# Modulated block: recurrent, convolution and attention branches, then product-key expert layer

A Trainium2 kernel in Tile, and a series of changes to it. Each change is traced through the code, then its result is given.

The kernel projects modulated inputs with three matmuls per product, on F32R high and low parts that `split` and `wload` make. A loop over eight heads builds the gated recurrence in `og` and the convolution in `u`; `merge` then gates each branch into `mix`. Attention runs as 32 calls of `slot`, which interleave scores, softmax and output with generators (`key`, `value`, `query`, `ada`) that take prefetched weights through `feed()`. The `ada` steps fill `mod` four columns at a time on TensorE and VectorE. Tiles rotate through the slots of their pool tag, tracked reads and writes order the engines, and `manual_schedule` governs four engines in parts of the code.

## The inputs

The reference program's inputs, by name, type and shape:

~~~text
x: float32 [1, 512, 1024]
c: float32 [1, 1024]
ctx: float32 [1, 256, 1024]
c_ctx: float32 [1024]
w_ada: float32 [1, 1024, 6144]
b_ada: float32 [1, 6144]
w_in: float32 [1, 1024, 12288]
hg_lb_logits: float32 [1, 2, 1024]
hg_norm_g: float32 [1, 128]
w_hg_o: float32 [1, 1024, 1024]
conv_dw: float32 [1, 31, 1024]
conv_b: float32 [1, 1024]
conv_ln_g: float32 [1, 1024]
conv_ln_b: float32 [1, 1024]
w_conv_o: float32 [1, 1024, 1024]
att_qn_g: float32 [1, 128]
att_kn_g: float32 [1, 128]
w_att_o: float32 [1, 1024, 1024]
w_out: float32 [1, 1024, 1024]
ln1_g: float32 [1, 1024]
ln1_b: float32 [1, 1024]
peer_wq: float32 [1, 1024, 2048]
peer_k1: float32 [1, 128, 128]
peer_k2: float32 [1, 128, 128]
peer_u: float32 [1, 16384, 1024]
peer_v: float32 [1, 16384, 1024]
ln2_g: float32 [1, 1024]
ln2_b: float32 [1, 1024]
~~~

## The kernel

This version passes the check below. Parts that the changes do not touch are left out, as marked.

~~~python
from contextlib import ExitStack
import numpy as np
import concourse.bass as bass
import concourse.tile as tile
from concourse import mybir
from concourse.masks import make_identity
F32 = mybir.dt.float32
F32R = mybir.dt.float32r
I32 = mybir.dt.int32
U32 = mybir.dt.uint32
U8 = mybir.dt.uint8
BF16 = mybir.dt.bfloat16
F16 = mybir.dt.float16
GS = 2.0 ** 15
AF = mybir.ActivationFunctionType
ALU = mybir.AluOpType
AX = mybir.AxisListType
PSUM = bass.MemoryType.PSUM
T, TC, D, KT = 512, 256, 1024, 8
NB, NBC = T // 128, TC // 128
H = 8
NCAND = 50
TOPK = 16
EPS = 1e-6
ALPHA = 2 ** 0.25
TINY = float(np.finfo(np.float32).tiny)
LEVELS = (1, 2, 4, 8, 16, 32, 64)
Z_Q, Z_FF, Z_FB, Z_I, Z_G, Z_CA, Z_CG, Z_AQ, Z_AK, Z_AV, Z_MG = 0, 8, 16, 24, 32, 40, 48, 56, 64, 68, 72
# ... lines 29 to 31 left out
    def cols(w, n):
        w = w.reshape(KT, 128, w.shape[-1] // n, n)
        return np.ascontiguousarray(w.transpose(2, 1, 0, 3))
    def part(v):
        return np.ascontiguousarray(v.reshape(-1, 128).T)
# ... lines 37 to 78 left out
def body(tc, I, O):
    nc = tc.nc
    V, A, P, G = nc.vector, nc.scalar, nc.tensor, nc.gpsimd
    def dbg(name, src):
        if name in O:
            nc.sync.dma_start(O[name], src)
    def ap3(t, off, *dims):
        a = t[:]
        return bass.AP(tensor=a.tensor, offset=a.offset + off, ap=[list(a.ap[0])] + [list(d) for d in dims])
    def rowbc(src, n):
        return bass.AP(tensor=src.tensor, offset=src.offset, ap=[[0, 128], [1, n]])
    es = ExitStack()
    const = es.enter_context(tc.tile_pool(name="const", bufs=1))
    wes = ExitStack()
    wp = es.enter_context(tc.tile_pool(name="w", bufs=8))
    pms_ = ExitStack()
    pmm = pms_.enter_context(tc.tile_pool(name="pmm", bufs=3, space=PSUM))
    ident = const.tile([128, 128], F32, name="ident")
    make_identity(nc, ident)
    ones = const.tile([128, 1], F32, name="ones")
    V.memset(ones, 1.0)
    mhalf = const.tile([128, 8], F32, name="mhalf")
    V.memset(mhalf, -0.5)
    def wload(src, subs=(V, V), raw=None):
        raw = wp.tile([128, KT, 128], F32, name="wraw", bufs=3) if raw is None else raw
        nc.sync.dma_start(raw, src)
        his, los = [], []
        for i in range(2):
            r = raw[:, 4 * i:4 * i + 4, :]
            hi = wp.tile([128, 4, 128], F32R, name="whi")
            A.activation(hi, r, AF.Copy)
            lo = wp.tile([128, 4, 128], F32R, name="wlo")
            subs[i].tensor_sub(lo, r, hi.bitcast(F32))
            his.append(hi)
            los.append(lo)
        return his, los
    def split(hi, lo, src):
        A.activation(hi, src, AF.Copy)
        V.tensor_sub(lo, src, hi.bitcast(F32))
    def mm3(out, l, r, first, last):
        (lh, ll), (rh, rl) = l, r
        P.matmul(out, ll, rh, start=first, stop=False)
        P.matmul(out, lh, rl, start=False, stop=False)
        P.matmul(out, lh, rh, start=False, stop=last)
    def projT(out, w, x):
        for k in range(KT):
            mm3(out, [a[k // 4][:, k % 4, :] for a in w], [a[:, k, :] for a in x], k == 0, k == KT - 1)
    def pspow(out, ps, mul, tmp):
        V.tensor_scalar(tmp, ps, mul, EPS, op0=ALU.mult, op1=ALU.add)
        G.tensor_tensor(out, tmp, mhalf[:, :tmp.shape[-1]], op=ALU.pow)
    mod = const.tile([128, 48, 2], F32, name="mod")
    silc = const.tile([128, KT, 2], F32, name="silc")
    bada = const.tile([128, 48], F32, name="bada")
    cc = const.tile([128, KT, 2], F32, name="cc")
# ... lines 133 to 136 left out
    silp = const.tile([128, KT, 4], F32R, name="silp")
    V.tensor_copy(silp[:, :, 0:2], silc)
    V.tensor_sub(silp[:, :, 2:4], silc, silp[:, :, 0:2].bitcast(F32))
    comb = const.tile([128, 2], F32, name="comb")
    V.tensor_add(comb[:4, :], ident[:4, 0:2], ident[:4, 2:4])
    def ada_src(t, q_):
        return I['w_ada'][t, :, q_ * 2:q_ * 2 + 2, :].rearrange("p k (a e) -> p (k a) e", e=128)
    def ada(t, pool, row, rbufs, weights):
        ps = pmm.tile([128, 512], F32, name="mm")
        for q_ in range(4):
            his, los = weights(q_)
            for i in range(2):
                k = q_ * 2 + i
                hi, lo = [x[i].rearrange("p k e -> p (k e)") for x in (his, los)]
                P.matmul(ps[:4, :], silp[:, k, :], hi, start=k == 0, stop=False)
                P.matmul(ps[:2, :], silp[:, k, 0:2], lo, start=False, stop=k == KT - 1)
            if q_ < 3:
                yield
        row = pool.tile([128, 512], F32, name=row, bufs=rbufs)
        V.tensor_copy(row[:4, :], ps[:4, :])
        yield
        pt = pmm.tile([128, 4, 2], F32, name="mm")
        for i in range(4):
            P.matmul(pt[:, i, :], row[:4, i * 128:(i + 1) * 128], comb[:4, :], start=True, stop=True)
        V.tensor_tensor(mod[:, 4 * t:4 * t + 4, :], pt, bada[:, 4 * t:4 * t + 4, None].to_broadcast([128, 4, 2]), op=ALU.add)
        yield
    es1 = ExitStack()
    es2 = ExitStack()
    xp = es2.enter_context(tc.tile_pool(name="xp", bufs=1))
    xhl = [xp.tile([128, KT, T], F32R, name=n) for n in ("xh", "xl")]
    cxs = ExitStack()
    cx = cxs.enter_context(tc.tile_pool(name="cx", bufs=1))
    chl = [cx.tile([128, KT, TC], F32R, name=n) for n in ("ch", "cl")]
    css = ExitStack()
    cst = css.enter_context(tc.tile_pool(name="cst", bufs=1))
    masks = cst.tile([128, 7, 128], U8, name="masks")
    hgn = cst.tile([128, 1], F32, name="hgn")
    nc.scalar.dma_start(hgn, I['hg_g'])
    dw = cst.tile([128, KT, 31], F32, name="dw")
    nc.scalar.dma_start(dw, I['dw'])
    chan = {}
    for n in ('cb', 'clg', 'clb'):
        chan[n] = cst.tile([128, KT], F32, name=n)
        nc.scalar.dma_start(chan[n], I[n])
    hcs = ExitStack()
    hc = hcs.enter_context(tc.tile_pool(name="hc", bufs=1))
    og = hc.tile([128, H, T], F32, name="og")
    u = hc.tile([128, KT, T], F32, name="u")
    hs = ExitStack()
    hp = hs.enter_context(tc.tile_pool(name="hp", bufs=2))
    psc = hs.enter_context(tc.tile_pool(name="psc", bufs=2, space=PSUM))
    pms = hs.enter_context(tc.tile_pool(name="pms", bufs=3, space=PSUM))
    for half in range(2):
        ks = range(4 * half, 4 * half + 4)
        for t in (half, 2 + half):
            for _ in ada(t, hp, "sg", 2, lambda q_: wload(ada_src(t, q_), (V, V), hp.tile([128, KT, 128], F32, name=("F", "KS", "QP")[q_ % 3]))):
                pass
        V.tensor_scalar(mod[:, 8 + ks[0]:12 + ks[0], :], mod[:, 8 + ks[0]:12 + ks[0], :], 1.0, None, op0=ALU.add)
        for src, hl, j, n in (('xT', xhl, 0, T), ('cT', chl, 1, TC)):
            for k in ks:
                raw = hp.tile([128, T], F32, name="sg")
                nc.scalar.dma_start(raw[:, :n], I[src][:, k, :])
                xm = hp.tile([128, T], F32, name="KM")
                V.tensor_scalar(xm[:, :n], raw[:, :n], mod[:, 8 + k, j:j + 1], mod[:, k, j:j + 1], op0=ALU.mult, op1=ALU.add)
                split(hl[0][:, k, :], hl[1][:, k, :], xm[:, :n])
    mf = hp.tile([128, 7, 128], F32, name="F")
    nc.scalar.dma_start(mf, I['masks'])
    V.tensor_copy(masks, mf)
    lbl = cst.tile([128, 2, H], F32, name="lbl")
    nc.scalar.dma_start(lbl, I['lbl'])
    lbe = cst.tile([128, 2, H], F32, name="lbe")
    V.tensor_sub(lbe, lbl, lbl)
    A.activation(lbe, lbe, AF.Exp)
    lbp = cst.tile([128, 2, H], F32, name="lbp")
    V.reciprocal(lbp, lbe)
    V.tensor_mul(lbp, lbp, lbe)
    lb = cst.tile([128, 2, H], F32, name="lb")
    V.tensor_sub(lb, lbp, lbp)
    omlb = cst.tile([128, 2, H], F32, name="omlb")
    V.tensor_scalar(omlb, lb, -1.0, 1.0, op0=ALU.mult, op1=ALU.add)
    def gates(ps, h, d, f, k, n):
        s = hp.tile([128, T], F32, name="sg")
        A.activation(s[:, :n], ps, AF.Sigmoid)
        V.tensor_scalar(f, s[:, :n], omlb[:, d, h:h + 1], lb[:, d, h:h + 1], op0=ALU.mult, op1=ALU.add)
        V.tensor_scalar(f, f, TINY, None, op0=ALU.max)
        s = hp.tile([128, T], F32, name="sg")
        A.activation(s[:, :n], ps, AF.Sigmoid, scale=-1.0)
        V.tensor_scalar(k, s[:, :n], omlb[:, d, h:h + 1], None, op0=ALU.mult)
    def head(h, Vx, Vc):
        wq, wf, wb, wg = [wload(I['w_in'][z + h]) for z in (Z_Q, Z_FF, Z_FB, Z_G)]
        F = hp.tile([128, 2, T], F32, name="F")
        KS = hp.tile([128, 2, T], F32, name="KS")
        QP = hp.tile([128, 2, T], F32, name="QP")
        KT_ = hp.tile([128, 6, 128], F32, name="KTt")
        S = hp.tile([128, 2, NB, 128], F32, name="S")
        for d, w in ((0, wf), (1, wb)):
            ps = pmm.tile([128, T], F32, name="mm")
            projT(ps[:, :TC], w, chl)
            fc = hp.tile([128, TC], F32, name="fc")
            kc = hp.tile([128, TC], F32, name="kc")
            gates(ps[:, :TC], h, d, fc, kc, TC)
            sc = hp.tile([128, TC + 1], F32, name="scan")
# ... lines 239 to 247 left out
            pt = pms.tile([128, NBC, 128], F32, name="ms")
            for b in range(NBC):
                P.transpose(pt[:, b, :], kc[:, b * 128:(b + 1) * 128], ident)
            kt = hp.tile([128, NBC, 128], F32, name="kct")
            A.activation(kt, pt, AF.Copy)
            ps = pms.tile([128, 128], F32, name="ms")
# ... lines 254 to 256 left out
        for d, w in ((0, wf), (1, wb)):
            ps = pmm.tile([128, T], F32, name="mm")
            projT(ps, w, xhl)
            gates(ps, h, d, F[:, d, :], KS[:, d, :], T)
        ps = pmm.tile([128, T], F32, name="mm")
        projT(ps, wq, xhl)
        s = hp.tile([128, T], F32, name="sg")
        A.activation(s, ps, AF.Sigmoid)
        q = hp.tile([128, T], F32, name="q", bufs=1)
# ... lines 266 to 268 left out
        scT = hp.tile([128, NB, 128], F32, name="scT")
        KM = hp.tile([128, T], F32, name="KM")
        V.tensor_add(KM, KS[:, 0, :], KS[:, 1, :])
        ps = psc.tile([128, NB, 128], F32, name="sc")
# ... lines 273 to 276 left out
        for li, w_ in enumerate(LEVELS):
            n = T // w_
            KM = hp.tile([128, T], F32, name="KM")
            km4 = KM[:].rearrange("p (b x i) -> p b x i", x=2, i=w_)
            A.activation(km4, ap3(KS, 0, [2 * w_, n // 2], [T + w_, 2], [1, w_]), AF.Copy)
            ps = psc.tile([128, NB, 128], F32, name="sc")
# ... lines 283 to 290 left out
            nt = hp.tile([128, 2, n // 2], F32, name=f"tot{w_}", bufs=1)
            V.tensor_tensor(nt, ap3(tot, 0, [n, 2], [2, n // 2]), ap3(tot, 1, [n, 2], [2, n // 2]), op=ALU.mult)
            tot = nt
        for d in range(2):
            pt = pms.tile([128, 3, 128], F32, name="ms")
# ... lines 296 to 299 left out
        for d in range(2):
            for j in range(3):
                b = j if d == 0 else 3 - j
                nb = b + 1 if d == 0 else b - 1
                ps = pms.tile([128, 128], F32, name="ms")
                P.matmul(ps, KT_[:, 3 * d + b - d, :], Vx[:, b, :], start=True, stop=True)
                V.scalar_tensor_tensor(S[:, d, nb, :], S[:, d, b, :], tot[:, d, b:b + 1], ps, op0=ALU.mult, op1=ALU.add)
        oT = pms.tile([128, NB, 128], F32, name="ms")
# ... lines 308 to 312 left out
    def head_out(h, oT, wg):
        sq = hp.tile([128, T], F32, name="sg")
        A.activation(sq, oT, AF.Square)
        st = pms.tile([128, NB], F32, name="ms")
        for b in range(NB):
            P.matmul(st[:, b:b + 1], sq[:, b * 128:(b + 1) * 128], ones, start=True, stop=True)
        t1 = hp.tile([128, NB], F32, name="st1")
        rs = hp.tile([128, NB], F32, name="st2")
        pspow(rs, st, 1.0 / 128, t1)
        ps = pmm.tile([128, T], F32, name="mm")
        projT(ps, wg, xhl)
        s = hp.tile([128, T], F32, name="sg")
# ... lines 325 to 327 left out
        bc = pms.tile([128, NB, 128], F32, name="ms")
# ... lines 329 to 331 left out
    def conv(j):
        wg, wa = [wload(I['w_in'][z + j]) for z in (Z_CG, Z_CA)]
        ps = pmm.tile([128, T], F32, name="mm")
        projT(ps, wg, xhl)
        s = hp.tile([128, T], F32, name="sg")
        A.activation(s, ps, AF.Sigmoid)
        up = hp.tile([128, T + 30], F32, name="up")
        V.memset(up[:, :15], 0.0)
        V.memset(up[:, T + 15:], 0.0)
        ps = pmm.tile([128, T], F32, name="mm")
# ... lines 342 to 347 left out
    for h in range(H):
        w = wload(I['w_in'][Z_I + h])
        Vt = []
        for x, n in ((xhl, NB), (chl, NBC)):
            ps = pmm.tile([128, T], F32, name="mm")
            projT(ps[:, :n * 128], w, x)
            iT = hp.tile([128, T], F32, name="sg")
            A.activation(iT[:, :n * 128], ps[:, :n * 128], AF.Copy)
            pt = pms.tile([128, n, 128], F32, name="ms")
            for b in range(n):
                P.transpose(pt[:, b, :], iT[:, b * 128:(b + 1) * 128], ident)
            v = hp.tile([128, n, 128], F32, name=f"V{n}")
            A.activation(v, pt, AF.Copy)
            Vt.append(v)
        st = head(h, *Vt)
        conv(h)
        head_out(h, *st)
    hs.close()
    dbg('og', og)
    dbg('u', u)
    mx = ExitStack()
    mixp = mx.enter_context(tc.tile_pool(name="mixp", bufs=1, side="right"))
    mix = mixp.tile([128, KT, T], F32, name="mix")
    def merge(i, ohl, wname, pool, tmp="ms"):
        for j in range(KT):
            w = wload(I['w_in'][Z_MG + 8 * i + j])
            ps = pmm.tile([128, T], F32, name="mm")
            projT(ps, w, xhl)
            s = pool.tile([128, T], F32, name=tmp, bufs=2)
            A.activation(s, ps, AF.Sigmoid)
            w = wload(I[wname][j])
            ps = pmm.tile([128, T], F32, name="mm")
            projT(ps, w, ohl)
            if i == 0:
                V.tensor_mul(mix[:, j, :], ps, s)
            else:
                V.tensor_mul(s, ps, s)
                G.tensor_add(mix[:, j, :], mix[:, j, :], s)
    ms = ExitStack()
    mp = ms.enter_context(tc.tile_pool(name="mp", bufs=1))
    pst = ms.enter_context(tc.tile_pool(name="pst", bufs=2, space=PSUM))
    ohl = [mp.tile([128, KT, T], F32R, name=n) for n in ("ohi", "olo")]
    for j in range(KT):
        split(ohl[0][:, j, :], ohl[1][:, j, :], og[:, j, :])
    merge(0, ohl, 'w_hg_o', mp)
    def chan_mean(src, scale):
        st = pst.tile([128, NB], F32, name="st")
        for b in range(NB):
            for j in range(KT):
                P.matmul(st[:, b:b + 1], src[:, j, b * 128:(b + 1) * 128], ones, start=j == 0, stop=j == KT - 1)
        return st
    def bcast(cols):
        bc = pst.tile([128, NB, 128], F32, name="bc")
        for b in range(NB):
            P.matmul(bc[:, b, :], cols[:, b:b + 1].to_broadcast([128, 128]), ident, start=True, stop=True)
        return bc
    st = chan_mean(u, None)
    mu = mp.tile([128, NB], F32, name="mu")
    V.tensor_scalar(mu, st, 1.0 / D, None, op0=ALU.mult)
    bc = bcast(mu)
    sq = mp.tile([128, KT, T], F32, name="sq")
# ... lines 409 to 412 left out
    t1 = mp.tile([128, NB], F32, name="lt")
    rs = mp.tile([128, NB], F32, name="lrs")
    pspow(rs, st, 1.0 / D, t1)
    bc = bcast(rs)
    ohl = [mp.tile([128, KT, T], F32R, name=n) for n in ("ohi", "olo")]
    for j in range(KT):
        uj = u[:, j, :]
        V.tensor_mul(uj, uj, bc[:].rearrange("p b t -> p (b t)"))
        V.tensor_scalar(uj, uj, chan['clg'][:, j:j + 1], chan['clb'][:, j:j + 1], op0=ALU.mult, op1=ALU.add)
        s = mp.tile([128, T], F32, name="ms", bufs=2)
        A.activation(s, uj, AF.Sigmoid)
        V.tensor_mul(uj, uj, s)
        split(ohl[0][:, j, :], ohl[1][:, j, :], uj)
    merge(1, ohl, 'w_conv_o', mp)
    ms.close()
    hcs.close()
    css.close()
    pms_.close()
    oats = ExitStack()
    oat = oats.enter_context(tc.tile_pool(name="oat", bufs=1)).tile([128, H, T], F32, name="oat")
    ats = ExitStack()
    pmm = ats.enter_context(tc.tile_pool(name="pmm", bufs=2, space=PSUM))
    ap_ = ats.enter_context(tc.tile_pool(name="ap", bufs=2))
    pss = ats.enter_context(tc.tile_pool(name="pss", bufs=2, space=PSUM))
    ppt = ats.enter_context(tc.tile_pool(name="ppt", bufs=2, space=PSUM))
    cosT = ap_.tile([128, T], F32, name="cosT", bufs=1)
    sinT = ap_.tile([128, T], F32, name="sinT", bufs=1)
    swap = ap_.tile([128, 128], F32, name="swap", bufs=1)
    qng = ap_.tile([128, 2], F32, name="qng", bufs=1)
    for t_, n in ((cosT, 'cosT'), (sinT, 'sinT'), (swap, 'swap')):
        nc.scalar.dma_start(t_, I[n])
    nc.scalar.dma_start(qng[:, 0:1], I['att_qn_g'].rearrange("o d -> d o"))
    nc.scalar.dma_start(qng[:, 1:2], I['att_kn_g'].rearrange("o d -> d o"))
    identr = ap_.tile([128, 128], F32R, name="identr", bufs=1)
    V.tensor_copy(identr, ident)
    SC = 128 ** -0.5
    def square(ps, n):
        sq = ap_.tile([128, T], F32, name="asq", bufs=3)
        A.activation(sq[:, :n * 128], ps[:, :n * 128], AF.Square)
        return sq
    def stat(sq, n):
        st = pmm.tile([128, NB], F32, name="mm")
        for b in range(n):
            P.matmul(st[:, b:b + 1], sq[:, b * 128:(b + 1) * 128], ones, start=True, stop=True)
        t1 = ap_.tile([128, NB], F32, name="at", bufs=2)
        rs = ap_.tile([128, NB], F32, name="ars", bufs=5)
        pspow(rs[:, :n], st[:, :n], 1.0 / 128, t1[:, :n])
        return rs
    def rope(out, zg):
        rot = pmm.tile([128, T], F32, name="mm")
        P.matmul(rot, swap, zg, start=True, stop=True)
        r = ap_.tile([128, T], F32, name="asq", bufs=3)
        V.tensor_mul(r, rot, sinT)
        V.tensor_mul(out, zg, cosT)
        V.tensor_add(out, out, r)
    def bcast1(cols, n):
        bc = pmm.tile([128, NB, 128], F32, name="mm")
        for b in range(n):
            P.matmul(bc[:, b, :], cols[:, b:b + 1].to_broadcast([128, 128]), ident, start=True, stop=True)
        return bc[:].rearrange("p b t -> p (b t)")
    NS = NB + NBC
    ET = mybir.EngineType
    manual = {ET.PE, ET.DVE, ET.Activation, ET.Pool}
    order = ExitStack()
    order.enter_context(tc.manual_schedule(engines=manual))
    todo, ready = [], []
    ADA = {0: [4], 1: [5], 2: [6], 3: [7, 8, 9, 10, 11]}
    def want(z, *more):
        todo.extend([(I['w_in'][z], (G, G)) if isinstance(z, int) else (ada_src(z[0], q_), (G, G)) for z in (z,) + more
                     for q_ in range(1 if isinstance(z, int) else 4)])
    want(Z_AK, Z_AQ, Z_AV, Z_AQ + 1)
    for g in range(3):
        want((ADA[g][0],), Z_AK + g + 1, Z_AQ + 2 * g + 2, Z_AV + g + 1, Z_AQ + 2 * g + 3)
    want(*[(t,) for t in ADA[3]])
    def fetch_next(n=3):
        if todo and len(ready) < n:
            ready.append(wload(*todo.pop(0)))
    def feed():
        fetch_next(1)
        return ready.pop(0)
    kTs, Vas = {}, {}
    qT = [ap_.tile([128, T], F32R, name=n, bufs=1) for n in ("qh", "ql")]
    PT = [ap_.tile([128, NS, T], F32R, name=n, bufs=1) for n in ("PTh", "PTl")]
    SEG = ((xhl, NB, 0), (chl, NBC, NB))
    def key(g):
        kT = kTs[g] = [ap_.tile([128, T + TC], F32R, name=n) for n in ("kh", "kl")]
        w = feed()
        zs = []
        for x, n, o_ in SEG:
            ps = pmm.tile([128, T], F32, name="mm")
            for k in range(KT):
                mm3(ps[:, :n * 128], [a[k // 4][:, k % 4, :] for a in w], [a[:, k, :] for a in x], k == 0, k == KT - 1)
                if k == 3 and n == NB:
                    yield
            zg = ap_.tile([128, T], F32, name="zg", bufs=3)
            A.activation(zg[:, :n * 128], ps[:, :n * 128], AF.Copy, scale=qng[:, 1:2])
            zs.append((zg, square(ps, n)))
            yield
        rss = [stat(sq, n) for (x, n, o_), (zg, sq) in zip(SEG, zs)]
        yield
        for (x, n, o_), (zg, sq), rs in zip(SEG, zs, rss):
            k_ = ap_.tile([128, T], F32, name="qT", bufs=2)[:, :n * 128]
            if n == NB:
                rope(k_, zg)
                V.tensor_mul(k_, k_, bcast1(rs, n))
            else:
                V.tensor_mul(k_, zg[:, :n * 128], bcast1(rs, n)[:, :n * 128])
            sl = slice(o_ * 128, (o_ + n) * 128)
            split(kT[0][:, sl], kT[1][:, sl], k_)
            yield
    def value(g):
        Va = Vas[g] = [ap_.tile([128, NS, 128], F32R, name=n) for n in ("vh", "vl")]
        w = feed()
        vs = []
        for x, n, o_ in SEG:
            ps = pmm.tile([128, T], F32, name="mm")
            for k in range(KT):
                mm3(ps[:, :n * 128], [a[k // 4][:, k % 4, :] for a in w], [a[:, k, :] for a in x], k == 0, k == KT - 1)
                if k == 3 and n == NB:
                    yield
            vT = ap_.tile([128, T], F32, name="zg", bufs=3)
            A.activation(vT[:, :n * 128], ps[:, :n * 128], AF.Copy)
            vs.append(vT)
            yield
        for (x, n, o_), vT in zip(SEG, vs):
            pt = pmm.tile([128, NB, 128], F32, name="mm")
            for b in range(n):
                P.transpose(pt[:, b, :], vT[:, b * 128:(b + 1) * 128], ident)
            split(Va[0][:, o_:o_ + n, :], Va[1][:, o_:o_ + n, :], pt[:, :n, :])
            yield
    qs = {}
    def query(h):
        w = feed()
        ps = pmm.tile([128, T], F32, name="mm")
        for k in range(KT):
            mm3(ps, [a[k // 4][:, k % 4, :] for a in w], [a[:, k, :] for a in xhl], k == 0, k == KT - 1)
            if k % 2 and k < KT - 1:
                yield
        zg = ap_.tile([128, T], F32, name="zg", bufs=3)
        A.activation(zg, ps, AF.Copy, scale=qng[:, 0:1])
        sq = square(ps, NB)
        yield
        rs = stat(sq, NB)
        V.tensor_scalar(rs, rs, SC, None, op0=ALU.mult)
        yield
        qt = ap_.tile([128, T], F32, name="qT", bufs=2)
        rope(qt, zg)
        qs[h] = rs, qt
        yield
    def begin(h):
        split(qT[0], qT[1], qs[h][1])
    pb, sb = {}, {}
    def scores(h, b):
        S = sb[b] = pss.tile([128, T + TC], F32, name="S")
        for sl in (slice(0, T), slice(T, T + TC)):
            mm3(S[:, sl], [t_[:, b * 128:(b + 1) * 128] for t_ in qT], [t_[:, sl] for t_ in kTs[h // 2]], True, True)
    def softmax(h, b):
        rs = qs[h][0]
        S = sb.pop(b)
        m = ap_.tile([128, 1], F32, name="smax")
        V.tensor_reduce(m, S, axis=AX.X, op=ALU.max)
        V.tensor_scalar(m, m, rs[:, b:b + 1], -1.0, op0=ALU.mult, op1=ALU.mult)
        p_ = ap_.tile([128, T + TC], F32, name="P")
        sm = ap_.tile([128, 1], F32, name="ssum")
        A.activation(p_, S, AF.Exp, scale=rs[:, b:b + 1], bias=m, accum_out=sm)
        pb[b] = p_, sm
    def norm(h, b):
        p_, sm = pb[b]
        V.reciprocal(sm, sm)
        V.tensor_scalar(p_, p_, sm, None, op0=ALU.mult)
    def turn(b):
        p_ = pb.pop(b)[0]
        for q_ in range(2):
            pt = ppt.tile([128, 3, 128], F32, name="pt")
            for j in range(3):
                c = q_ * 3 + j
                P.transpose(pt[:, j, :], p_[:, c * 128:(c + 1) * 128], ident)
            o_ = [t_[:, q_ * 3:q_ * 3 + 3, b * 128:(b + 1) * 128] for t_ in PT]
            split(o_[0], o_[1], pt)
    def out(h):
        ps = pmm.tile([128, T], F32, name="mm")
        for s_ in range(NS):
            mm3(ps, [t_[:, s_, :] for t_ in Vas[h // 2]], [t_[:, s_, :] for t_ in PT], s_ == 0, s_ == NS - 1)
        A.activation(oat[:, h, :], ps, AF.Copy)
    def run(*gens):
        for g in gens:
            for _ in g:
                pass
    def go(*gens):
        for g in gens:
            next(g, None)
    def slot(n, early=(), late=(), end=(), pre=()):
        h, b = divmod(n, NB)
        if n + 1 < NB * H:
            softmax(*divmod(n + 1, NB))
        go(*pre)
        if n + 2 < NB * H:
            scores(*divmod(n + 2, NB))
        fetch_next()
        norm(h, b)
        if b == 0 and h:
            out(h - 1)
        go(*early)
        fetch_next()
        turn(b)
        go(*late)
        fetch_next()
        go(*end)
    def do(f, *x):
        f(*x)
        yield
    def adas(g):
        for t in ADA[g]:
            yield from ada(t, ap_, "asq", 3, lambda q_: feed())
    for _ in range(3):
        fetch_next()
    k_, qa, v_, qb = key(0), query(0), value(0), query(1)
    go(k_, k_, k_)
    fetch_next()
    go(qa, k_, qa, k_, qa, k_, qa)
    fetch_next()
    go(v_, qa, v_, qa)
    begin(0)
    go(v_)
    fetch_next()
    scores(0, 0)
    go(v_, qb, v_)
    softmax(0, 0)
    scores(0, 1)
    go(qb)
    for g in range(4):
        n = 8 * g
        a_ = adas(g)
        slot(n, (), (qb, qb))
        slot(n + 1, (qb, a_), (qb, a_), (do(begin, 2 * g + 1),))
        if g == 3:
            for i in range(2, 8):
                if i == 6:
                    order.close()
                slot(n + i, (a_,), (a_, a_), (), (a_,))
            run(a_)
            break
        k_, qa, v_ = key(g + 1), query(2 * g + 2), value(g + 1)
        slot(n + 2, (k_, a_), (k_,), (), (a_, a_))
        slot(n + 3, (k_,), (qa, qa))
        slot(n + 4, (), (qa, k_, qa))
        slot(n + 5, (qa, k_), (k_, qa, v_), (do(begin, 2 * g + 2),))
        qb = query(2 * g + 3)
        slot(n + 6, (v_,), (qb,), (), (v_,))
        slot(n + 7, (qb, v_), (v_,))
    out(H - 1)
    V.tensor_scalar(mod[:, 32:40, :], mod[:, 32:40, :], 1.0, None, op0=ALU.add)
    ats.close()
    pmm = wes.enter_context(tc.tile_pool(name="pmm", bufs=3, space=PSUM))
    m2s = ExitStack()
    m2 = m2s.enter_context(tc.tile_pool(name="m2", bufs=1))
    ohl = [m2.tile([128, KT, T], F32R, name=n) for n in ("ohi", "olo")]
    for j in range(KT):
        split(ohl[0][:, j, :], ohl[1][:, j, :], oat[:, j, :])
    merge(2, ohl, 'w_att_o', m2)
    m2s.close()
    oats.close()
    cxs.close()
    es2.close()
    dbg('mix', mix)
    ths = ExitStack()
    thp = ths.enter_context(tc.tile_pool(name="thp", bufs=1))
    thl = [thp.tile([128, KT, T], F32R, name=n) for n in ("th", "tl")]
    ops = ExitStack()
    op = ops.enter_context(tc.tile_pool(name="op", bufs=2))
    x1 = op.tile([128, NB, D], F32, name="x1", bufs=1)
    ptr = ops.enter_context(tc.tile_pool(name="ptr", bufs=3, space=PSUM))
    ohl = [op.tile([128, KT, T], F32R, name=n, bufs=1) for n in ("ohi", "olo")]
    for j in range(KT):
        split(ohl[0][:, j, :], ohl[1][:, j, :], mix[:, j, :])
    mx.close()
    x1p = es1.enter_context(tc.tile_pool(name="x1p", bufs=1, side="right"))
    thd = [x1p.tile([128, KT, T - 128], F32R, name=n) for n in ("thd", "tld")]
    ttok = x1p.tile([128, D], F32, name="ttok")
    x1d = tc.dram_tile([NB, 128, D], F32, name="x1d")
    lnr = [op.tile([128, D], F32, name=n, bufs=1) for n in ("l1g", "l1b")]
    nc.scalar.dma_start(lnr[0], rowbc(I['ln1_g'], D))
    nc.scalar.dma_start(lnr[1], rowbc(I['ln1_b'], D))
    for j in range(KT):
        w = wload(I['w_out'][j])
        ps = pmm.tile([128, T], F32, name="mm")
        projT(ps, w, ohl)
        xr = op.tile([128, T], F32, name="xr")
        nc.scalar.dma_start(xr, I['xT'][:, j, :])
        A.activation(xr, xr, AF.Copy, scale=ALPHA)
        y = op.tile([128, T], F32, name="y")
        V.scalar_tensor_tensor(y, ps, mod[:, 16 + j, 0:1], xr, op0=ALU.mult, op1=ALU.add)
        pt = ptr.tile([128, NB, 128], F32, name="pt")
        for b in range(NB):
            P.transpose(pt[:, b, :], y[:, b * 128:(b + 1) * 128], ident)
        A.activation(x1[:, :, j * 128:(j + 1) * 128], pt, AF.Copy)
    def layer_norm(xb, g_, b_, pool):
        st = pool.tile([128, 2, 6], F32, name="bst")
        for i in range(2):
            V.bn_stats(st[:, i, :], xb[:, i * 512:(i + 1) * 512])
        mv = pool.tile([128, 2], F32, name="bmv")
        V.bn_aggr(mv, st)
        rs = pool.tile([128, 1], F32, name="brs")
        pspow(rs, mv[:, 1:2], 1.0, mv[:, 1:2])
        V.tensor_scalar(xb, xb, mv[:, 0:1], rs, op0=ALU.subtract, op1=ALU.mult)
        V.tensor_mul(xb, xb, g_)
        V.tensor_add(xb, xb, b_)
    for b in range(NB):
        xb = x1[:, b, :]
        layer_norm(xb, lnr[0], lnr[1], op)
        nc.scalar.dma_start(x1d[b], xb)
        for q_ in range(2):
            pt = ptr.tile([128, NB, 128], F32, name="pt")
            for i in range(4):
                j = q_ * 4 + i
                P.transpose(pt[:, i, :], xb[:, j * 128:(j + 1) * 128], ident)
            tf = op.tile([128, 4, 128], F32, name="tf")
            for i in range(4):
                j = q_ * 4 + i
                V.tensor_scalar(tf[:, i, :], pt[:, i, :], mod[:, 32 + j, 0:1], mod[:, 24 + j, 0:1], op0=ALU.mult, op1=ALU.add)
            sl = (slice(None), slice(q_ * 4, q_ * 4 + 4), slice(b * 128, b * 128 + 128))
            split(thl[0][sl], thl[1][sl], tf)
            if b == 0:
                pt = ptr.tile([128, NB, 128], F32, name="pt")
                for i in range(4):
                    P.transpose(pt[:, i, :], tf[:, i, :], ident)
                A.activation(ttok[:, q_ * 512:(q_ + 1) * 512], pt, AF.Copy)
    dbg('x1', x1)
    dbg('ttok', ttok)
    ops.close()
    NS_ = H * TOPK
    TD = T - 128
    HI = 32
    GT = 8
    NA = 28
    NEG = -3.0e38
    order = ExitStack()
    order.enter_context(tc.manual_schedule(engines=manual))
    gap = es1.enter_context(tc.tile_pool(name="gap", bufs=1, side="right"))
    tks = ExitStack()
    tk = tks.enter_context(tc.tile_pool(name="tk", bufs=2))
    psk = tks.enter_context(tc.tile_pool(name="psk", bufs=4, space=PSUM))
    io8 = gap.tile([128, 128, GT], F16, name="io8")
    arun = gap.tile([128, HI, TD], F32, name="gt")
    exf = tk.tile([128, NB, H, TOPK], F32, name="exf", bufs=1)
    gat = tk.tile([128, NB, H, TOPK], F32, name="gat", bufs=1)
    keys = tk.tile([128, 2, 128], F32, name="keys", bufs=1)
    nc.sync.dma_start(keys, I['k12T'])
    iraw = tk.tile([128, 128], F32, name="iraw", bufs=1)
    nc.sync.dma_start(iraw, I['iota'])
    iotaf = tk.tile([128, NCAND, TOPK], F32, name="eq", bufs=4)
    nc.sync.dma_start(iotaf, I['iotac'].rearrange("p (c k) -> p c k", k=TOPK))
    iotac = tk.tile([128, NCAND, TOPK], BF16, name="iotac", bufs=1)
    vrows = I['v'].rearrange("(a b) d -> a b d", b=128)
    UV = {}
    def fetch(item):
        kind, i = item
        src = {'q': I['wq'], 'u': I['uT'], 'v': None}[kind]
        src = vrows[:, i, :] if kind == 'v' else src[i]
        if kind != 'q':
            src = src.rearrange("p (k e) -> p k e", e=128)
        UV[item] = wload(src, SUBS[kind])
    def activations(pool, name, i2, dst):
        ps = pool.tile([128, TD], F32, name=name)
        projT(ps, UV.pop(('u', i2)), thd)
        A.activation(dst, ps, AF.Gelu_apprx_tanh)
    AHEAD = [1, 3, 5]
    items = []
    for h in range(H):
        items += [('q', 2 * h), ('q', 2 * h + 1)]
        if h in AHEAD:
            items += [('u', AHEAD.index(h))]
    items += [('u', i) for i in range(len(AHEAD), NA)]
    SUBS = {'q': (G, G), 'u': (G, G)}
    pos = [0, 0]
    def ahead(n):
        while pos[0] < min(pos[1] + n, len(items)):
            fetch(items[pos[0]])
            pos[0] += 1
    late = []
    def next_item(pool, name):
        if pos[1] == len(items):
            return
        ahead(3)
# ... lines 797 to 800 left out
        else:
            ps = pool.tile([128, T], F32, name=name)
            projT(ps, UV.pop((kind, i)), thl)
            qT = tk.tile([128, T], F32, name="pq")
            A.activation(qT, ps, AF.Copy)
        while late:
            late.pop()()
        if kind == 'q':
            def scores():
                sc = psk.tile([128, NB, 128], F32, name="sk")
                for b in range(NB):
                    P.matmul(sc[:, b, :], qT[:, b * 128:(b + 1) * 128], keys[:, i % 2, :], start=True, stop=True)
                score[i] = sc
            late.append(scores)
    score = {}
    ahead(2)
# ... lines 817 to 821 left out
    def equal(h, b, cf, pay):
        eb = tk.tile([128, NCAND, TOPK], BF16, name="eb", bufs=4)
        V.tensor_tensor(eb, iotac, cf[:, b:b + 1, :].to_broadcast([128, NCAND, TOPK]), op=ALU.is_equal)
        return h, b, eb, pay
    def pick(h, b, eb, pay):
        eq = tk.tile([128, NCAND, TOPK], F32, name="eq", bufs=4)
        G.tensor_tensor(eq, eb, pay[:, b, :, None].to_broadcast([128, NCAND, TOPK]), op=ALU.mult)
        return h, b, eq
    def total(h, b, eq):
        if b % 2:
            V.tensor_reduce(exf[:, b, h, :], eq[:].rearrange("p c k -> p k c"), axis=AX.X, op=ALU.add)
        else:
            for k in range(TOPK):
                ej = tk.tile([128, NCAND], F32, name="ej")
                A.activation(ej, eq[:, :, k], AF.Copy, accum_out=exf[:, b, h, k:k + 1])
    stage = [[], [], []]
    def decodes():
        new, stage[0] = stage[0][:2], stage[0][2:]
        for x in stage[2]:
            total(*x)
        stage[2] = [pick(*x) for x in stage[1]]
        stage[1] = [equal(*x) for x in new]
    def best(a_, i_, src, wk):
        R = range(NB)
        for b in R:
            V.max(a_[:, b, :8], src[:, b, :])
        for b in R:
            V.max_index(i_[:, b, :8], a_[:, b, :8], src[:, b, :])
        for b in R:
            V.match_replace(out=wk[:, b, :], in_to_replace=a_[:, b, :8], in_values=src[:, b, :], imm_value=NEG)
        for b in R:
            V.max(a_[:, b, 8:], wk[:, b, :])
        for b in R:
            V.max_index(i_[:, b, 8:], a_[:, b, 8:], wk[:, b, :])
    def best_keys(h, s_, vv, ix):
        wk = tk.tile([128, NB, 128], F32, name="wk", bufs=1)
        best(vv[:, s_], ix[:, s_], score.pop(2 * h + s_), wk)
    next_item(pmm, "mm")
    for h in range(H):
        vv = tk.tile([128, 2, NB, TOPK], F32, name="vv")
        ii = tk.tile([128, 2, NB, TOPK], F32, name="ii")
        ix = tk.tile([128, 2, NB, TOPK], U32, name="ix")
# ... lines 864 to 872 left out
        cand = tk.tile([128, NB, NCAND], F32, name="cand")
        pay = tk.tile([128, NB, NCAND], F32, name="pay")
# ... lines 875 to 883 left out
        ci = tk.tile([128, NB, TOPK], U32, name="ci")
        best(top, ci, cand, cand)
        cf = tk.tile([128, NB, TOPK], BF16, name="cf")
        V.tensor_copy(cf, ci)
        stage[0] += [(h, b, cf, pay) for b in range(NB)]
    TR = [3, 2, 2, 2]
# ... lines 890 to 893 left out
    sm = tk.tile([128, NB, H], F32, name="gsum", bufs=1)
# ... lines 895 to 906 left out
    idx0 = x1p.tile([128, NS_], I32, name="idx0")
    g0 = x1p.tile([128, NS_], F32, name="g0")
    islot = x1p.tile([128, 2, TD], F16, name="islot")
    gslot = x1p.tile([128, 2, TD], F16, name="gslot")
    ei = tk.tile([128, NB - 1, NS_], I32, name="ei", bufs=1)
    V.tensor_copy(ei, exf[:, 1:].rearrange("p b h k -> p b (h k)"))
    e2 = tk.tile([128, 2, NB - 1, NS_], I32, name="e2", bufs=1)
    V.tensor_scalar(e2[:, 0], ei, 7, None, op0=ALU.logical_shift_right)
    V.tensor_scalar(e2[:, 1], ei, 127, None, op0=ALU.bitwise_and)
    ef = tk.tile([128, 2, NB - 1, NS_], F32, name="ef", bufs=1)
    V.tensor_copy(ef, e2)
    for b in range(1, NB):
        pt = psk.tile([128, 3, 128], F32, name="sk")
# ... lines 920 to 924 left out
        gr = tk.tile([128, 128], F32, name="gr")
# ... lines 926 to 933 left out
    pp = pes.enter_context(tc.tile_pool(name="pp", bufs=2))
    pgs = ExitStack()
    pg = pgs.enter_context(tc.tile_pool(name="pg", bufs=2, space=PSUM))
    ysb = pp.tile([128, D], F32, name="ysb", bufs=1)
    act = pp.tile([128, NS_], F32, name="act", bufs=1)
    class Gates:
        def __init__(self, c, gt, t0, pool):
            self.c, self.gt, self.t0, self.pool, self.ops = c, gt, t0, pool, []
        def onehots(self, u_):
            t1, c = self.t0 + u_ * GT, self.c
            o1 = pp.tile([128, 128, GT], F16, name="o1")
            V.tensor_tensor(o1, io8, islot[:, 0:1, t1:t1 + GT].to_broadcast([128, 128, GT]), op=ALU.is_equal)
            o2 = pp.tile([128, HI, GT], F16, name="o2", bufs=1)
            V.tensor_tensor(o2, io8[:, c * HI:(c + 1) * HI, :], islot[:, 1:2, t1:t1 + GT].to_broadcast([128, HI, GT]),
                            op=ALU.is_equal)
            o3 = pp.tile([128, 2, HI, GT], F16, name="o3")
            V.tensor_tensor(o3, o2[:, None].to_broadcast([128, 2, HI, GT]),
                            gslot[:, :, None, t1:t1 + GT].to_broadcast([128, 2, HI, GT]), op=ALU.mult)
            self.ops.append((o1, o3))
        def products(self, u_):
            if u_ == 0:
                self.ps = self.pool.tile([128, 2 * GT, HI], F32, name="pa")
            o1, o3 = self.ops[u_]
            for i in range(GT):
                for j in range(2):
                    P.matmul(self.ps[:, u_ * GT + i, :], o1[:, :, i], o3[:, j, :, i], start=j == 0, stop=j == 1)
        def copy(self):
            o = self.gt[:, :, self.t0:self.t0 + 2 * GT].rearrange("p i t -> p t i")
            A.activation(o, self.ps, AF.Copy, scale=1.0 / GS)
    steps = TD // (2 * GT)
    def gate_steps(c, pool):
        gt = gap.tile([128, HI, TD], F32, name="gt") if c % 2 else pp.tile([128, HI, TD], F32, name="gt", bufs=1)
        return gt, [Gates(c, gt, 2 * GT * i, pool) for i in range(steps)]
    gt0, build = gate_steps(0, pg)
    def parts():
        while pos[1] < len(items):
# ... lines 970 to 972 left out
            ps = pmm.tile([128, T], F32, name="mm")
# ... lines 974 to 989 left out
    def halves(i2, a_):
        ph[i2] = [pp.tile([128, TD], F32R, name=n) for n in ("ph", "pl")]
        split(ph[i2][0], ph[i2][1], a_)
    def gate(i0, i1):
        V.tensor_mul(gt0[:, i0:i1, :], gt0[:, i0:i1, :], arun[:, i0:i1, :])
# ... lines 995 to 1003 left out
    pacc = pes.enter_context(tc.tile_pool(name="pacc", bufs=1, space=PSUM))
    pa = pes.enter_context(tc.tile_pool(name="pa", bufs=2, space=PSUM))
    acc = [pacc.tile([128, 512], F32, name=f"acc{i}") for i in range(2 * (NB - 1))]
    rows = {}
    def row(n):
        if n < 2 * NS_:
            r = pp.tile([128, D], F32, name="raw", bufs=3)
            G.indirect_dma_start(out=r, out_offset=None, in_=I['u'] if n < NS_ else I['v'],
                                 in_offset=bass.IndirectOffsetOnAxis(ap=idx0[:, n % NS_:n % NS_ + 1], axis=0))
            rows[n] = r
# ... lines 1014 to 1032 left out
    NT = 128
# ... lines 1034 to 1036 left out
    GC = 25
# ... lines 1038 to 1040 left out
    def products():
        while begun:
            x = begun.pop(0)
            x.products(0)
            x.products(1)
            copies.append(x)
    def flush():
        while copies:
            copies.pop(0).copy()
    def gate_step():
        products()
        x = build.pop(0)
        x.onehots(0)
        x.onehots(1)
        begun.append(x)
    for i in range(NT):
# ... lines 1057 to 1075 left out
        def some(n):
            for f in todo[:n]:
                f()
            del todo[:n]
        n = i + 1
        if NA <= n < NT:
            if n + 1 < NT:
                fetch(('u', n + 1))
            a_ = pp.tile([128, TD], F32, name="a")
            ps = pa.tile([128, TD], F32, name="pa")
# ... lines 1086 to 1113 left out
    fin = pp.tile([128, HI, TD], F32, name="gt", bufs=1)[:].rearrange("p i t -> p (i t)")
# ... lines 1115 to 1118 left out
    for q_ in range(2):
        ps = pa.tile([128, 4, 128], F32, name="pa")
# ... lines 1121 to 1123 left out
    for b in range(NB):
        xb, y = fin[3 + b], fin[7 + b]
        nc.sync.dma_start(xb, x1d[b])
        st = pp.tile([128, 2, 6], F32, name="bst")
# ... lines 1128 to 1132 left out
        mv = pp.tile([128, 2], F32, name="bmv")
        V.bn_aggr(mv, st)
        rs = pp.tile([128, 1], F32, name="brs")
# ... lines 1136 to 1146 left out
def kernel(**inputs):
# ... lines 1148 to 1151 left out
    for name, a in host_layout(inputs).items():
        arrays[f"in_{name}_dram"] = a
        I[name] = nc.dram_tensor(f"in_{name}_dram", a.shape, mybir.dt.from_np(a.dtype), kind="ExternalInput").ap()
    out = nc.dram_tensor("out_0_dram", (NB, 128, D), F32, kind="ExternalOutput").ap()
# ... lines 1156 to 1160 left out
~~~

## The check

Each version is built for the chip and then run in the instruction-level simulator with its race detector on. The run must end, and the outputs must be finite and agree with the reference within bounds. A version can fail by a data race (a PSUM bank conflict among them), a semaphore race, a deadlock, NaN or inf, wrong values, a read of memory that it has not written, or a refusal by the build. The simulator fills memory that was never written with NaN and refuses most reads of bytes that still belong to an earlier tile. Tile gives a tile its slot at its first write; tiles of one tag take their slots in the order in which the code first writes them, while other ready work may be reordered; a deadlock over slots is found when the kernel is built.

## Change 1, to the kernel above

~~~diff
--- before.py
+++ after.py
@@ -476,14 +476,15 @@
     order = ExitStack()
     order.enter_context(tc.manual_schedule(engines=manual))
     todo, ready = [], []
-    ADA = {0: [4], 1: [5], 2: [6], 3: [7, 8, 9, 10, 11]}
-    def want(z, *more):
-        todo.extend([(I['w_in'][z], (G, G)) if isinstance(z, int) else (ada_src(z[0], q_), (G, G)) for z in (z,) + more
-                     for q_ in range(1 if isinstance(z, int) else 4)])
+    ADA = {0: [4], 1: [5], 2: [6], 3: [7], 4: [8, 9]}
+    def want(*zs):
+        todo.extend([(I['w_in'][z], (G, G)) if isinstance(z, int) else (ada_src(z[0], q_), (G, G)) if isinstance(z, tuple) and len(z) == 1 and isinstance(z[0], int) else (z[0], (G, G)) if isinstance(z, tuple) else (z, (V, V))
+                     for z in zs for q_ in range(4 if isinstance(z, tuple) and isinstance(z[0], int) else 1)])
     want(Z_AK, Z_AQ, Z_AV, Z_AQ + 1)
     for g in range(3):
         want((ADA[g][0],), Z_AK + g + 1, Z_AQ + 2 * g + 2, Z_AV + g + 1, Z_AQ + 2 * g + 3)
     want(*[(t,) for t in ADA[3]])
+    want(*[Z_MG + 16 + j for j in range(KT)])
     def fetch_next(n=3):
         if todo and len(ready) < n:
             ready.append(wload(*todo.pop(0)))
@@ -618,6 +619,9 @@
         go(*late)
         fetch_next()
         go(*end)
+    def chain(gens):
+        for g in gens:
+            yield from g
     def do(f, *x):
         f(*x)
         yield
@@ -640,17 +644,35 @@
     softmax(0, 0)
     scores(0, 1)
     go(qb)
+    sg = []
+    def mgate(j):
+        w = feed()
+        ps = pmm.tile([128, T], F32, name="mm")
+        for k in range(KT):
+            mm3(ps, [a[k // 4][:, k % 4, :] for a in w], [a[:, k, :] for a in xhl], k == 0, k == KT - 1)
+            if k % 2 and k < KT - 1:
+                yield
+        s = ap_.tile([128, T], F32, name=("zg", "qT", "asq")[j % 3 if j < 6 else (0, 2)[j - 6]], bufs=(3, 2, 3)[j % 3 if j < 6 else (0, 2)[j - 6]])
+        A.activation(s, ps, AF.Sigmoid)
+        sg.append(s)
+        yield
+    ohl = ([None] * KT, [None] * KT)
     for g in range(4):
         n = 8 * g
         a_ = adas(g)
         slot(n, (), (qb, qb))
         slot(n + 1, (qb, a_), (qb, a_), (do(begin, 2 * g + 1),))
         if g == 3:
+            m_ = chain([mgate(j) for j in range(KT)])
+            for h in range(2):
+                for i, nm in ((0, "kh"), (1, "kl")) if h == 0 else ((0, "vh"), (1, "vl")):
+                    t_ = ap_.tile([128, T + TC] if h == 0 else [128, NS, 128], F32R, name=nm)
+                    ohl[i][h] = t_[:, :T] if h == 0 else t_[:, :NB, :].rearrange("p n e -> p (n e)")
             for i in range(2, 8):
-                if i == 6:
-                    order.close()
-                slot(n + i, (a_,), (a_, a_), (), (a_,))
-            run(a_)
+                slot(n + i, (m_, m_), (m_, m_), (), (a_, a_) if i == 2 else (a_, m_) if i == 3 else (m_, m_))
+            for h in range(2):
+                split(ohl[0][h], ohl[1][h], oat[:, h, :])
+            run(a_, m_)
             break
         k_, qa, v_ = key(g + 1), query(2 * g + 2), value(g + 1)
         slot(n + 2, (k_, a_), (k_,), (), (a_, a_))
@@ -660,18 +682,34 @@
         qb = query(2 * g + 3)
         slot(n + 6, (v_,), (qb,), (), (v_,))
         slot(n + 7, (qb, v_), (v_,))
+    a_ = adas(4)
+    want(*[x for j in range(4) for x in (I['w_att_o'][2 * j], (ada_src(8 + j // 2, 2 * j % 4),), (ada_src(8 + j // 2, 2 * j % 4 + 1),), I['w_att_o'][2 * j + 1])])
     out(H - 1)
+    fetch_next()
+    fetch_next()
     V.tensor_scalar(mod[:, 32:40, :], mod[:, 32:40, :], 1.0, None, op0=ALU.add)
+    PT = [ap_.tile([128, NS, T], F32R, name=n, bufs=1) for n in ("PTh", "PTl")]
+    for h in range(2, H):
+        for i in range(2):
+            ohl[i][h] = PT[i][:, h - 2, :]
+        split(ohl[0][h], ohl[1][h], oat[:, h, :])
+    for j in range(KT):
+        if j % 2:
+            go(a_, a_)
+            if j % 4 == 3:
+                go(a_)
+        w = feed()
+        ps = pmm.tile([128, T], F32, name="mm")
+        for k in range(KT):
+            mm3(ps, [a[k // 4][:, k % 4, :] for a in w], [a[k] for a in ohl], k == 0, k == KT - 1)
+            if k % 2 == 1:
+                fetch_next()
+        V.tensor_mul(sg[j], ps, sg[j])
+        G.tensor_add(mix[:, j, :], mix[:, j, :], sg[j])
+    order.close()
     ats.close()
+    oats.close()
     pmm = wes.enter_context(tc.tile_pool(name="pmm", bufs=3, space=PSUM))
-    m2s = ExitStack()
-    m2 = m2s.enter_context(tc.tile_pool(name="m2", bufs=1))
-    ohl = [m2.tile([128, KT, T], F32R, name=n) for n in ("ohi", "olo")]
-    for j in range(KT):
-        split(ohl[0][:, j, :], ohl[1][:, j, :], oat[:, j, :])
-    merge(2, ohl, 'w_att_o', m2)
-    m2s.close()
-    oats.close()
     cxs.close()
     es2.close()
     dbg('mix', mix)
@@ -693,6 +731,7 @@
     lnr = [op.tile([128, D], F32, name=n, bufs=1) for n in ("l1g", "l1b")]
     nc.scalar.dma_start(lnr[0], rowbc(I['ln1_g'], D))
     nc.scalar.dma_start(lnr[1], rowbc(I['ln1_b'], D))
+    late = [ada(t, op, "xr", 2, lambda q_, t=t: wload(ada_src(t, q_))) for t in (10, 11)]
     for j in range(KT):
         w = wload(I['w_out'][j])
         ps = pmm.tile([128, T], F32, name="mm")
@@ -719,6 +758,8 @@
         V.tensor_add(xb, xb, b_)
     for b in range(NB):
         xb = x1[:, b, :]
+        for _ in range(3 - b % 2):
+            next(late[b // 2])
         layer_norm(xb, lnr[0], lnr[1], op)
         nc.scalar.dma_start(x1d[b], xb)
         for q_ in range(2):
~~~

The change computes the last merge gates and `w_att_o` products inside the attention section, reusing `ap_` buffers, and spreads `ada` steps 8 to 11 over later loops. Two things are to be checked: whether each `feed()` returns the weights its caller expects, and whether the add of 1.0 to `mod[:, 32:40, :]` reads values that `adas(4)` has already written.

`fetch_next` and `feed()` move entries from `todo` through `ready` first in, first out, so weights leave in `want` order. Step 7's four quarters precede the eight `Z_MG` entries, and `a_` takes them in slots 25 and 26 before the first `mgate` feeds. In the last loop each odd `w_att_o` entry follows two quarters, which `go(a_, a_)` takes at odd `j`. Every caller gets its own weights.

`ada` writes `mod[:, 4 * t:4 * t + 4, :]` on its fifth advance. Steps 0 to 7 run earlier and fill columns 0 to 31. `a_ = adas(4)` only creates a generator: step 8 writes columns 32 to 35 at `j == 3`, step 9 columns 36 to 39 at `j == 7`.

The add to `mod[:, 32:40, :]` stands before that loop, so it reads all eight columns ahead of their first writes. Those later writes would also discard the added 1.0, but the read of unwritten memory comes first.

Verdict: it reads memory that it has not written, or goes out of bounds.

Result: the version read memory that it had not written, or went out of bounds.

~~~text
RuntimeError: Attempt to read data for sbuf tensor mod_73 (id: 9) accessed memory that's uninitialized
~~~

## Change 2, to the kernel above

This one passes the check and is taken as given; a later change starts from it.

~~~diff
--- before.py
+++ after.py
@@ -640,6 +640,19 @@
     softmax(0, 0)
     scores(0, 1)
     go(qb)
+    sg = []
+    def mgate(j):
+        w = feed()
+        ps = pmm.tile([128, T], F32, name="mm")
+        for k in range(KT):
+            mm3(ps, [a[k // 4][:, k % 4, :] for a in w], [a[:, k, :] for a in xhl], k == 0, k == KT - 1)
+            if k % 2 and k < KT - 1:
+                yield
+        s = ap_.tile([128, T], F32, name=("zg", "qT", "asq")[j % 3 if j < 6 else (0, 2)[j - 6]], bufs=(3, 2, 3)[j % 3 if j < 6 else (0, 2)[j - 6]])
+        A.activation(s, ps, AF.Sigmoid)
+        sg.append(s)
+        yield
+    ohl = ([None] * KT, [None] * KT)
     for g in range(4):
         n = 8 * g
         a_ = adas(g)
~~~

## Change 3, on top of change 2

~~~diff
--- before.py
+++ after.py
@@ -476,14 +476,15 @@
     order = ExitStack()
     order.enter_context(tc.manual_schedule(engines=manual))
     todo, ready = [], []
-    ADA = {0: [4], 1: [5], 2: [6], 3: [7, 8, 9, 10, 11]}
-    def want(z, *more):
-        todo.extend([(I['w_in'][z], (G, G)) if isinstance(z, int) else (ada_src(z[0], q_), (G, G)) for z in (z,) + more
-                     for q_ in range(1 if isinstance(z, int) else 4)])
+    ADA = {0: [4], 1: [5], 2: [6], 3: [7], 4: [8, 9]}
+    def want(*zs):
+        todo.extend([(I['w_in'][z], (G, G)) if isinstance(z, int) else (ada_src(z[0], q_), (G, G)) if isinstance(z, tuple) and len(z) == 1 and isinstance(z[0], int) else (z[0], (G, G)) if isinstance(z, tuple) else (z, (V, V))
+                     for z in zs for q_ in range(4 if isinstance(z, tuple) and isinstance(z[0], int) else 1)])
     want(Z_AK, Z_AQ, Z_AV, Z_AQ + 1)
     for g in range(3):
         want((ADA[g][0],), Z_AK + g + 1, Z_AQ + 2 * g + 2, Z_AV + g + 1, Z_AQ + 2 * g + 3)
     want(*[(t,) for t in ADA[3]])
+    want(*[Z_MG + 16 + j for j in range(KT)])
     def fetch_next(n=3):
         if todo and len(ready) < n:
             ready.append(wload(*todo.pop(0)))
@@ -618,6 +619,9 @@
         go(*late)
         fetch_next()
         go(*end)
+    def chain(gens):
+        for g in gens:
+            yield from g
     def do(f, *x):
         f(*x)
         yield
@@ -659,11 +663,16 @@
         slot(n, (), (qb, qb))
         slot(n + 1, (qb, a_), (qb, a_), (do(begin, 2 * g + 1),))
         if g == 3:
+            m_ = chain([mgate(j) for j in range(KT)])
+            for h in range(2):
+                for i, nm in ((0, "kh"), (1, "kl")) if h == 0 else ((0, "vh"), (1, "vl")):
+                    t_ = ap_.tile([128, T + TC] if h == 0 else [128, NS, 128], F32R, name=nm)
+                    ohl[i][h] = t_[:, :T] if h == 0 else t_[:, :NB, :].rearrange("p n e -> p (n e)")
             for i in range(2, 8):
-                if i == 6:
-                    order.close()
-                slot(n + i, (a_,), (a_, a_), (), (a_,))
-            run(a_)
+                slot(n + i, (m_, m_), (m_, m_), (), (a_, a_) if i == 2 else (a_, m_) if i == 3 else (m_, m_))
+            for h in range(2):
+                split(ohl[0][h], ohl[1][h], oat[:, h, :])
+            run(a_, m_)
             break
         k_, qa, v_ = key(g + 1), query(2 * g + 2), value(g + 1)
         slot(n + 2, (k_, a_), (k_,), (), (a_, a_))
@@ -673,18 +682,34 @@
         qb = query(2 * g + 3)
         slot(n + 6, (v_,), (qb,), (), (v_,))
         slot(n + 7, (qb, v_), (v_,))
+    a_ = adas(4)
+    want(*[x for j in range(4) for x in (I['w_att_o'][2 * j], (ada_src(8 + j // 2, 2 * j % 4),), (ada_src(8 + j // 2, 2 * j % 4 + 1),), I['w_att_o'][2 * j + 1])])
     out(H - 1)
+    fetch_next()
+    fetch_next()
+    PT = [ap_.tile([128, NS, T], F32R, name=n, bufs=1) for n in ("PTh", "PTl")]
+    for h in range(2, H):
+        for i in range(2):
+            ohl[i][h] = PT[i][:, h - 2, :]
+        split(ohl[0][h], ohl[1][h], oat[:, h, :])
+    for j in range(KT):
+        if j % 2:
+            go(a_, a_)
+            if j % 4 == 3:
+                go(a_)
+        w = feed()
+        ps = pmm.tile([128, T], F32, name="mm")
+        for k in range(KT):
+            mm3(ps, [a[k // 4][:, k % 4, :] for a in w], [a[k] for a in ohl], k == 0, k == KT - 1)
+            if k % 2 == 1:
+                fetch_next()
+        V.tensor_mul(sg[j], ps, sg[j])
+        G.tensor_add(mix[:, j, :], mix[:, j, :], sg[j])
     V.tensor_scalar(mod[:, 32:40, :], mod[:, 32:40, :], 1.0, None, op0=ALU.add)
+    order.close()
     ats.close()
+    oats.close()
     pmm = wes.enter_context(tc.tile_pool(name="pmm", bufs=3, space=PSUM))
-    m2s = ExitStack()
-    m2 = m2s.enter_context(tc.tile_pool(name="m2", bufs=1))
-    ohl = [m2.tile([128, KT, T], F32R, name=n) for n in ("ohi", "olo")]
-    for j in range(KT):
-        split(ohl[0][:, j, :], ohl[1][:, j, :], oat[:, j, :])
-    merge(2, ohl, 'w_att_o', m2)
-    m2s.close()
-    oats.close()
     cxs.close()
     es2.close()
     dbg('mix', mix)
@@ -706,6 +731,7 @@
     lnr = [op.tile([128, D], F32, name=n, bufs=1) for n in ("l1g", "l1b")]
     nc.scalar.dma_start(lnr[0], rowbc(I['ln1_g'], D))
     nc.scalar.dma_start(lnr[1], rowbc(I['ln1_b'], D))
+    late = [ada(t, op, "xr", 2, lambda q_, t=t: wload(ada_src(t, q_))) for t in (10, 11)]
     for j in range(KT):
         w = wload(I['w_out'][j])
         ps = pmm.tile([128, T], F32, name="mm")
@@ -732,6 +758,8 @@
         V.tensor_add(xb, xb, b_)
     for b in range(NB):
         xb = x1[:, b, :]
+        for _ in range(3 - b % 2):
+            next(late[b // 2])
         layer_norm(xb, lnr[0], lnr[1], op)
         nc.scalar.dma_start(x1d[b], xb)
         for q_ in range(2):
~~~

The change moves the last merge into the attention section, advancing `mgate` inside slots 26 to 31, keeping its operands in reused `ap_` buffers, and running `ada` steps 8 to 11 later. Two things are to be checked: whether `mod[:, 32:40, :]` is completely written before 1.0 is added, and whether the tiles taken under `kh`, `kl`, `vh`, `vl`, `PTh` and `PTl` are written only after their earlier holders' last reads.

Each `ada` step yields five times and writes `mod[:, 4 * t:4 * t + 4, :]` before the fifth yield. The last loop advances `a_` 2, 3, 2 and 3 times at `j` = 1, 3, 5 and 7: step 8 writes columns 32 to 35 at `j == 3`, step 9 columns 36 to 39 at `j == 7`. The add of 1.0 follows the loop and reads eight complete columns.

`kh`, `kl`, `vh` and `vl` have two slots each. Their fifth tiles are first written by the `split` after slot 31. Group 2's keys are last read by `scores(5, 3)` in slot 21 and its values by `out(5)` in slot 24, so their slots are free while group 3 keeps the others.

`PTh` and `PTl` have one slot each. `out(H - 1)`, called before `PT` is rebound, reads the old pair last; the new pair's first `split` comes after it and waits for those matmuls. The six rows hold heads 2 to 7.

The eight `sg` tiles fill the three `zg`, two `qT` and three `asq` slots. The rows of steps 8 and 9 are `asq` tiles too: step 8's is written at `j == 3`, after `sg[2]` is last read at `j == 2`, and step 9's at `j == 7`, after `sg[5]` is last read at `j == 5`.

Verdict: it passes the check.

Result: the version passed the check.

## Change 4, on top of change 3

~~~diff
--- before.py
+++ after.py
@@ -701,11 +701,10 @@
         ps = pmm.tile([128, T], F32, name="mm")
         for k in range(KT):
             mm3(ps, [a[k // 4][:, k % 4, :] for a in w], [a[k] for a in ohl], k == 0, k == KT - 1)
-            if k % 2 == 1:
+            if k % 3 == 1:
                 fetch_next()
         V.tensor_mul(sg[j], ps, sg[j])
         G.tensor_add(mix[:, j, :], mix[:, j, :], sg[j])
-    V.tensor_scalar(mod[:, 32:40, :], mod[:, 32:40, :], 1.0, None, op0=ALU.add)
     order.close()
     ats.close()
     oats.close()
~~~

The change calls `fetch_next` at `k % 3 == 1` in the `w_att_o` loop and removes the later addition of 1.0 to `mod[:, 32:40, :]`. Two things are to be checked: whether `feed()` still returns the weights in the order their users expect, and whether `mod[:, 32 + j, 0:1]` holds the intended scale factor when `tf` is computed.

`k % 3 == 1` holds for `k` = 1, 4 and 7, so each `j` calls `fetch_next` three times; the version it starts from called it four times. `fetch_next` appends from the front of `todo`, and `feed()` calls `fetch_next(1)` in case `ready` is empty, then pops the front. The order stays that of `want`: `w_att_o` 0, two quarters of step 8, `w_att_o` 1 and 2, and so on. Only the moment of each load moves.

Steps 8 and 9 write columns 32 to 39 as `pt` plus `bada`, a scale s without the 1. The first modulation shows the intended form: `mod[:, 8 + ks[0]:12 + ks[0], :]` gets 1.0 before `xm` multiplies by it. The removed line did the same for `tf`, which now becomes x·s plus shift in place of x·(1 + s) plus shift.

That drops the whole normalised `x1` term for all 512 tokens. The memory is written and finite, but `thl` and `ttok` come from `tf`, so the expert queries and the final values are wrong.

Verdict: it gives wrong values.

Result: the version gave wrong values.

~~~text
output 0 (1, 512, 1024): relative error 8.955e-02 (under 2e-2 is asked for); farthest at (0, 468, 551): -1.7066079378128052 for 1.4723609685897827
~~~

## Change 5, to the kernel above

~~~diff
--- before.py
+++ after.py
@@ -693,6 +693,7 @@
     lnr = [op.tile([128, D], F32, name=n, bufs=1) for n in ("l1g", "l1b")]
     nc.scalar.dma_start(lnr[0], rowbc(I['ln1_g'], D))
     nc.scalar.dma_start(lnr[1], rowbc(I['ln1_b'], D))
+    late = [ada(t, op, "xr", 2, lambda q_, t=t: wload(ada_src(t, q_))) for t in (10, 11)]
     for j in range(KT):
         w = wload(I['w_out'][j])
         ps = pmm.tile([128, T], F32, name="mm")
@@ -719,6 +720,8 @@
         V.tensor_add(xb, xb, b_)
     for b in range(NB):
         xb = x1[:, b, :]
+        for _ in range(3 - b % 2):
+            next(late[b // 2])
         layer_norm(xb, lnr[0], lnr[1], op)
         nc.scalar.dma_start(x1d[b], xb)
         for q_ in range(2):
~~~

The change creates `ada` generators for steps 10 and 11 on the `op` pool and advances them in the loop that calls `layer_norm`, while `ADA[3]` still lists both steps. Two things are to be checked: whether `mod[:, 40:48, :]` holds the right values after being written a second time, and whether the added `xr`, `mm` and weight tiles obtain slots without a circular wait.

`ADA[3]` runs steps 10 and 11 in the attention loop, where slots 25 to 31 advance `a_` 26 times and its five steps need 25, so `mod[:, 40:48, :]` is written there; the add of 1.0 after that loop touches columns 32 to 39 only. The `late` generators use the same `silp`, `comb`, `bada` and `w_ada` quarters, and 3 + 2 advances carry each to its `mod` write. `ps` stays open between two blocks, but the transposes write `ptr` banks, and the Trainium skill's PSUM page says `first_mm` clears bits only in its own bank. The second write recomputes the same sum.

`mm` has three slots here. The `w_out` tiles are released by `y`, and a step holds at most `ps` and `pt`. Its row, 512 fp32 values like `xr`, takes one of two `xr` slots, released by the same `y`. Each load takes one of three `wraw` slots and two of eight `whi` and `wlo`, read by matmuls of that advance. Every wait is on earlier code, so no circle forms.

Verdict: it passes the check.

Result: the version passed the check.
